# A change to a kernel

A Trainium2 kernel in Tile. Each change is traced through the code before it is run; then its result is given, and at the end why.

## The inputs

From the reference program:

~~~python
D_MODEL = 1024
BATCH = 1
SEQ = 512
DEPTH = 1
DEC_BATCH = 1
DEC_SEQ = 64
PAST_LEN = 1024
CHUNK = 64
EPS = 1e-6
D_FF = 4096
SSD_HEADS = 16
SSD_HEAD_DIM = 64
SSD_WIDTH = SSD_HEADS * SSD_HEAD_DIM
SSD_GROUPS = 4
SSD_STATE = 128
SSD_CONV = 4
SSD_CONV_DIM = SSD_WIDTH + 2 * SSD_GROUPS * SSD_STATE
ATT_HEADS = 8
ATT_HEAD_DIM = 64
ATT_WIDTH = ATT_HEADS * ATT_HEAD_DIM
ATT_LEFT_CHUNKS = 8
ATT_PAST = ATT_LEFT_CHUNKS * CHUNK
REL_CLIP = 128
MLSTM_HEADS = 4
MLSTM_HEAD_DIM = 128
MLSTM_WIDTH = MLSTM_HEADS * MLSTM_HEAD_DIM
IN_SIZES = (SSD_WIDTH, SSD_CONV_DIM, SSD_HEADS,
            ATT_WIDTH, ATT_WIDTH, ATT_WIDTH,
            MLSTM_WIDTH, MLSTM_WIDTH, MLSTM_WIDTH, MLSTM_WIDTH, MLSTM_HEADS, MLSTM_HEADS,
            3 * D_MODEL)
IN_DIM = sum(IN_SIZES)
kernel_name = "hybrid_streaming_ssd_band_mlstm_step"
~~~

The reference program's inputs, by name, type and shape:

~~~text
x_prompt: float32 [1, 512, 1024]
x_sample: float32 [1, 64, 1024]
cache_attn_k: float32 [1, 1, 512, 8, 64]
cache_attn_v: float32 [1, 1, 512, 8, 64]
state_ssd: float32 [1, 1, 16, 64, 128]
state_ssd_conv: float32 [1, 1, 3, 2048]
state_mlstm_c: float32 [1, 1, 4, 128, 128]
state_mlstm_n: float32 [1, 1, 4, 128]
state_mlstm_m: float32 [1, 1, 4]
norm_ffn1: float32 [1, 1024]
w_ffn1_in: float32 [1, 1024, 8192]
w_ffn1_out: float32 [1, 4096, 1024]
norm_mix: float32 [1, 1024]
w_in: float32 [1, 1024, 9752]
ssd_conv_w: float32 [1, 4, 2048]
ssd_conv_b: float32 [1, 2048]
ssd_dt_bias: float32 [1, 16]
ssd_a_log: float32 [1, 16]
ssd_d: float32 [1, 16]
ssd_norm: float32 [1, 1024]
attn_rel_bias: float32 [1, 257, 8]
mlstm_gate_bias: float32 [1, 8]
mlstm_norm: float32 [1, 512]
w_proj_ssd: float32 [1, 1024, 1024]
w_proj_attn: float32 [1, 512, 1024]
w_proj_mlstm: float32 [1, 512, 1024]
w_out: float32 [1, 1024, 1024]
norm_ffn2: float32 [1, 1024]
w_ffn2_in: float32 [1, 1024, 8192]
w_ffn2_out: float32 [1, 4096, 1024]
final_norm: float32 [1024]
~~~

## The kernel

This version passes the check below. Parts that the changes do not touch are left out, as marked.

~~~python
from collections import deque
from contextlib import ExitStack, contextmanager, nullcontext
from functools import partial
import numpy as np
import concourse.bass as bass
import concourse.tile as tile
from concourse import mybir
from concourse.masks import make_identity
F32 = mybir.dt.float32
F32R = mybir.dt.float32r
AF = mybir.ActivationFunctionType
ALU = mybir.AluOpType
AX = mybir.AxisListType
T = 576
TP = 512
HALVES = ((0, 256), (256, 320))
CH = [(0, 128), (128, 128), (256, 128), (384, 128), (512, 64)]
NB = 51
NS = 123
FH = 288
NPLAIN = 4
BUFS = {"g": 9, "t": 5, "P": 4, "Q": 2, "bias": 2}
FBUFS = {"P": 5, "g": 5, "s": 3}
WBUFS = {"wr": 5, "wx": 4, "wy": 2, "ph": 6, "pl": 6}
PBUFS = {"s": 2, "x": 2, "v": 1}
NWARM = 14
AHEAD = 5
EVAC = 300
NGATES = {10: 0, 11: 4}
STAY = (8, 9, 10, 11)
ORDER = [(c[0], int(c[1])) for c in "a0 a1 m0 s0 a2 a3 s1 m1 s2 m2 s3 m3".split()]
TC = {"schedule_with_timeline_sim": True}
C_G1, C_GM, C_GS, C_G2, C_GF = 0, 8, 16, 24, 32
C_D = 40
C_CW = 48
C_CB = 112
C_ML = 128
C_GB = 132
C_AL = 183
C_M0 = 134
C_CS = 135
C_N = 203
O_Z, O_X, O_B, O_C, O_DT = 0, 1024, 2048, 2560, 3072
O_AQ, O_AK, O_AV = 3088, 3600, 4112
O_MQ, O_MK, O_MV, O_MO, O_MI, O_MF = 4624, 5136, 5648, 6160, 6672, 6676
O_GS, O_GA, O_GM = 6680, 7704, 8728
class Rows(list):
    def __getitem__(self, at):
        p, k, t = at
        return super().__getitem__(k)[p, t]
class Hybrid:
    def __init__(self, ctx, tc, I, O):
        self.tc, self.nc, self.I, self.O = tc, tc.nc, I, O
        self.op = None
        self.stay = {}
        self.plan = []
        self.splan = []
        self.ahead = {}
        self.pin = {}
        self.b_i = 0
        self.jobs, self.gap, self.side = deque(), 0, iter(())
        nc = self.nc
        self.const = ctx.enter_context(tc.tile_pool(name="const", bufs=1))
        self.dram = ctx.enter_context(tc.tile_pool(name="scr", bufs=1, space=bass.MemoryType.DRAM))
        c = self.const
        self.R1 = c.tile([128, 8, T], F32, name="R1")
        self.rs = c.tile([128, T], F32, name="rs")
        self.small = ctx.enter_context(tc.tile_pool(name="small", bufs=8, reuse_waits="tile"))
        self.wt = ctx.enter_context(tc.tile_pool(name="wt", bufs=1, reuse_waits="tile"))
        self.xs = self.dram.tile([128, 8, T], F32, name="xs")
        self.ys = [self.dram.tile([128, T], F32, name=f"ys{i}") for i in range(16)]
        self.gs = [self.dram.tile([128, T], F32, name=f"gs{i}") for i in range(24)]
        self.scr = self.dram.tile([24, T], F32, name="scr_rows")
    @contextmanager
    def pools(self, name, **which):
        with ExitStack() as s:
            for n, kw in which.items():
                kw = kw or {}
                setattr(self, n, s.enter_context(self.tc.tile_pool(name=name + n, bufs=1, reuse_waits="tile", **kw)))
            yield
    PS = dict(space=bass.MemoryType.PSUM)
    def operand_tiles(self, pool):
        TG, ops = {}, {}
        for group in ((self.T_X1,), (self.T_X4,), (self.T_X3, self.T_A11), (self.T_A22,), (self.T_A21, self.T_X2)):
            n = len(group)
            hl = [pool.tile([128, n, 4, FH], F32R, name=f"T{p}{n}{group[0]}") for p in "HL"]
            TG[group[0]] = hl
            for i, t in enumerate(group):
                ops[t] = [v[:, i, :, :] for v in hl]
        return TG, ops
    def pair_of(self, pool, shape, names):
        return [pool.tile(shape, F32R, name=n) for n in names]
    @contextmanager
    def ffn_phase(self, name):
        with self.wide(name), self.pools(name, tp=None, wp=None):
            self.mixer = False
            self.TG, self.T = self.operand_tiles(self.tp)
            self.hidden = ExitStack()
            self.hidden_tiles(name)
            yield
            self.hidden.close()
    @contextmanager
    def wide(self, name):
        with self.pools(name, acc=self.PS, psp=self.PS):
            self.pbufs = {"x": 2}
            self.banks, self.bank_i = 6, 0
            yield
    def hidden_tiles(self, name):
        self.hidden.close()
        self.hidden.enter_context(self.pools(name, yp=dict(side="right"), qp=dict(side="right")))
        self.sqp = self.qp, {"na": 1, "sq": 2}
        self.YH, self.YL = self.pair_of(self.yp, [128, 8, T], ("YH", "YL"))
    def t(self, tag, shape=(128, T)):
        pool = self.gp if tag == "g" else self.fp
        return pool.tile(list(shape), F32, name=tag, tag=tag, bufs=BUFS[tag])
    def P(self, shape=(128, T)):
        pool, bufs = (self.fp, BUFS["P"]) if self.mixer else (self.wp, FBUFS["P"])
        return pool.tile(list(shape), F32, name="P", tag="P", bufs=bufs)
    def Q(self, shape=(128, 5, 128)):
        return self.fp.tile(list(shape), F32, name="Q", tag="Q", bufs=BUFS["Q"])
    def unit(self, shape, tag, bufs):
        return self.fp.tile(list(shape), F32, name=tag, tag=tag, bufs=bufs)
    def b(self, step, r0):
        i = 2 + self.b_i % 2 * 3
        self.b_i += 1
        self.nc.scalar.dma_start(self.R1[:, i:i + 2, :], self.rows(r0, 128, step))
        return [self.R1[:, i + j, :] for j in range(3)]
    def bank(self):
        i = self.bank_i % self.banks
        self.bank_i += 1
        return self.acc.tile([128, 512], F32, name="acc", tag=f"acc{i}", bufs=1)
    def half_bank(self, i):
        return self.acc.tile([128, 512], F32, name="acc", tag=f"acc{i}", bufs=1)[:, :FH]
    def ps(self, tag):
        return self.psp.tile([128, 512], F32, name="ps_" + tag, tag=tag, bufs=self.pbufs[tag])
    def squares(self, tag):
        pool, bufs = self.sqp
        if pool is self.op:
            return self.op.tile([128, T], F32, name=bufs[tag], tag=bufs[tag], bufs=2)[:, :320]
        if pool is self.wp:
            o = self.ring("wr") if tag == "na" else pool.tile([128, T], F32, name="g", tag="g", bufs=FBUFS["g"])
            return o[:, :320]
        return pool.tile([128, 320], F32, name=tag, tag=tag, bufs=bufs[tag])
    def sm(self):
        return self.small.tile([128, 8], F32, name="sm", tag="sm")
    def setup(self):
        nc, c = self.nc, self.const
        self.cst = c.tile([128, C_N], F32, name="cst")
        self.ones = c.tile([128, 128], F32, name="ones")
        nc.gpsimd.memset(self.ones, 1.0)
        self.mhalf = c.tile([128, 1], F32, name="mhalf")
# ... lines 152 to 154 left out
        for _ in range(NWARM):
            nc.tensor.matmul(warm[:, :128], self.ones, self.ones, start=True, stop=True)
        self.ident = c.tile([128, 128], F32, name="ident")
        make_identity(nc, self.ident)
        self.mask = c.tile([128, 128], F32, name="mask")
        nc.gpsimd.affine_select(out=self.mask, in_=self.ones, compare_op=ALU.is_ge, fill=0.0,
                                base=0, pattern=[[1, 128]], channel_multiplier=-1)
        self.zero = c.tile([128, 3], F32, name="zero")
        nc.gpsimd.memset(self.zero, 0.0)
    def weights(self, desc):
        nc = self.nc
        if desc in self.ahead:
            return self.ahead.pop(desc)
        i = len(self.plan)
        self.plan.append(desc)
        out = []
        for c in range(0, 1024, 512):
            w = self.ring("wr")
            nc.sync.dma_start(w, self.I["wblk"][i][:, c:c + 512])
            out.append(self.parts(w))
        return out
    def ring(self, tag, dt=F32, shape=(128, 512)):
        pool = self.gp if tag == "wy" else self.wt
        return pool.tile(list(shape), dt, name=tag, tag=tag, bufs=WBUFS[tag])
    def parts(self, src):
        n = src.shape[1]
        return self.split(src, self.ring("ph", F32R)[:, :n], self.ring("pl", F32R)[:, :n])
    def col(self, name, n0):
        return (name, 0, 1024, n0, 128), [(0, 128, 8)]
    def matmuls(self, ps, h, parts, c0, step, nk, xh, xl, k0):
        nc = self.nc
        a, n = HALVES[h]
        for k in range(nk):
            o = k * step + c0
            hi, lo = parts[o // 512]
            wsl = slice(o % 512, o % 512 + 128)
            for i, (wt, xx) in enumerate(((hi, xh), (hi, xl), (lo, xh))):
                nc.tensor.matmul(ps[:, :n], wt[:, wsl], xx[:, k0 + k, a:a + n],
                                 start=(k == 0 and i == 0), stop=(k == nk - 1 and i == 2))
    def gemm(self, tiles, xh, xl, k0=0, half_major=False, order=(0, 1)):
# ... lines 195 to 207 left out
        for desc, outs in tiles:
            wt = self.weights(desc)
            for c0, evac in outs:
                for h in range(2):
# ... lines 212 to 214 left out
                    evac(h, ps[:, :n], slice(a, a + n))
    def split(self, src, hi, lo):
        self.nc.scalar.copy(hi, src)
        self.nc.vector.tensor_tensor(lo, src, hi.bitcast(F32), op=ALU.subtract)
        return hi, lo
    def sumsq(self, x, k, h, acc, first=None):
        nc = self.nc
        a, n = HALVES[h]
        if first is True or first is None and k == 0:
            nc.scalar.activation(acc[:, :n], x[:, k, a:a + n], AF.Square)
            return
        sq = self.squares("sq")
        nc.scalar.activation(sq[:, :n], x[:, k, a:a + n], AF.Square)
        nc.vector.tensor_tensor(acc[:, :n], acc[:, :n], sq[:, :n], op=ALU.add)
    def rsqrt(self, r, src, m, scale, eps=1e-6):
        nc = self.nc
        first = nc.vector.tensor_scalar(r[:, :m], src, scale, eps, op0=ALU.mult, op1=ALU.add)
        second = nc.gpsimd.tensor_tensor(r[:, :m], r[:, :m], self.mhalf.broadcast_to([128, m]), op=ALU.pow)
        return first.ins, second.ins
    def total(self, sqs, n, pt):
        for c in range((n + 127) // 128):
            L = min(128, n - c * 128)
            for i, sq in enumerate(sqs):
                last = self.nc.tensor.matmul(pt[:L, c:c + 1], sq[:, c * 128:c * 128 + L], self.ones[:, 0:1],
                                             start=(i == 0), stop=(i == len(sqs) - 1))
        return last.ins
    def spread(self, pt, n):
        nc = self.nc
        r = self.sm()
        m = n // 128
        first = self.rsqrt(r, pt[:, :m], m, 1.0 / 1024)
        if n % 128:
            nc.vector.tensor_scalar(r[:64, m:m + 1], pt[:64, m:m + 1], 1.0 / 1024, 1e-6, op0=ALU.mult, op1=ALU.add)
            nc.gpsimd.tensor_tensor(r[:64, m:m + 1], r[:64, m:m + 1], self.mhalf[:64], op=ALU.pow)
        ps = self.ps("x")
        for c in range((n + 127) // 128):
            L = min(128, n - c * 128)
            nc.tensor.matmul(ps[:, c * 128:c * 128 + L], r[:L, c:c + 1].broadcast_to([L, 128]), self.ident[:L, :L],
                             start=True, stop=True)
        return ps, first
    def scaled(self, x, g0, hi, lo, k, sl, tile=False):
        nc = self.nc
        g = self.cst[:, g0 + k:g0 + k + 1]
        x = x if tile else x[:, k, sl]
        nc.scalar.activation(hi[:, k, sl], x, AF.Copy, scale=g)
        nc.vector.scalar_tensor_tensor(lo[:, k, sl], x, g, hi[:, k, sl].bitcast(F32),
                                       op0=ALU.mult, op1=ALU.subtract)
    def norm(self, x, g0, hi, lo):
        nc = self.nc
        with self.tc.high_priority(offset=1500):
            for h, (a, n) in enumerate(HALVES):
                sl = slice(a, a + n)
                acc = self.squares("na")
                for k in range(8):
                    self.scaled(x, g0, hi, lo, k, sl)
                    self.sumsq(x, k, h, acc)
                pt = self.ps("x")
                self.total([acc], n, pt)
                nc.scalar.copy(self.rs[:, sl], self.spread(pt, n)[0][:, :n])
    def norm_first(self, x, g0, hi, lo, pin):
        nc, tc = self.nc, self.tc
        after = []
        for h, (a, n) in enumerate(HALVES):
            sl = slice(a, a + n)
            sq = self.s0.tile([128, 8, n], F32, name="sq0", tag=f"sq{h}")
            pt = self.ps("x")
            with ExitStack() as order:
                for i in after:
                    order.enter_context(tc.issue_after(i))
                for k in range(8):
                    self.scaled(x, g0, hi, lo, k, sl)
                    nc.gpsimd.tensor_tensor(sq[:, k, :], x[:, k, sl], x[:, k, sl], op=ALU.mult)
                    if k:
                        nc.vector.tensor_tensor(sq[:, 0, :], sq[:, 0, :], sq[:, k, :], op=ALU.add)
                with tc.high_priority(offset=1500):
                    last = self.total([sq[:, 0, :]], n, pt)
                    if h == 0:
                        self.pin[pin] = last
                    ps, after = self.spread(pt, n)
                    nc.scalar.copy(self.rs[:, sl], ps[:, :n])
    def norm_out(self, x, g0, out):
        nc = self.nc
        with self.tc.high_priority(offset=1500):
            for h in (1, 0):
                a, n = HALVES[h]
                sl = slice(a, a + n)
                acc = self.squares("na")
                pt = self.ps("x")
                for k in range(8):
                    if h == 0 and k == 7:
                        sq = self.squares("sq")
                        nc.scalar.activation(sq[:, :n], x[:, k, sl], AF.Square)
                        self.total([acc, sq], n, pt)
                    else:
                        self.sumsq(x, k, h, acc)
                    nc.scalar.activation(x[:, k, sl], x[:, k, sl], AF.Copy, scale=self.cst[:, g0 + k:g0 + k + 1])
                if h:
                    self.total([acc], n, pt)
                    ps, _ = self.spread(pt, n)
                    rb = self.rs[:, :320]
                    nc.scalar.copy(rb, ps[:, :n])
                else:
                    r = self.sm()
                    self.rsqrt(r, pt[:, :2], 2, 1.0 / 1024)
        tr = [self.bank() for _ in range(4)]
        for k in range(8):
            for c in range(2):
                nc.tensor.transpose(tr[2 * c + k // 4][:, (k % 4) * 128:(k % 4 + 1) * 128],
                                    x[:, k, c * 128:(c + 1) * 128], self.ident)
        for i in range(4):
            o = self.ring("wr")
            if i % 2:
                nc.vector.tensor_scalar(o, tr[i], r[:, i // 2:i // 2 + 1], None, op0=ALU.mult)
            else:
                nc.scalar.activation(o, tr[i], AF.Copy, scale=r[:, i // 2:i // 2 + 1])
            eng = nc.sync if i % 2 else nc.scalar
            eng.dma_start(out[0][i // 2 * 128:(i // 2 + 1) * 128, i % 2 * 512:(i % 2 + 1) * 512], o)
        a, n = HALVES[1]
        sl = slice(a, a + n)
        for k in range(8):
            eng = nc.gpsimd if k % 2 else nc.vector
            eng.tensor_tensor(x[:, k, sl], x[:, k, sl], rb, op=ALU.mult)
            if k % 4 == 3:
                nc.sync.dma_start(out[1].rearrange("(k p) t -> p k t", p=128)[:, k - 3:k + 1, :], x[:, k - 3:k + 1, sl])
    def operands(self, x, g0, kk):
        nc = self.nc
        put = lambda src, t: self.split(src, *(v[:, :, kk, :] for v in self.TG[t]))
        buf = lambda tag: self.op.tile([128, 2, FH], F32, name=tag, tag=tag, bufs=2)
        b1, b2 = buf("xk"), buf("xk")
        for xk, k in ((b1, kk), (b2, kk + 4)):
            nc.vector.scalar_tensor_tensor(xk.rearrange("p h t -> p (h t)"), x[:, k, :],
                                           self.cst[:, g0 + k:g0 + k + 1], self.rs, op0=ALU.mult, op1=ALU.mult)
        put(b1[:, 0:1, :], self.T_X4)
        put(b2[:, 1:2, :], self.T_X1)
        d1 = buf("xd")
        nc.vector.tensor_tensor(d1, b1, b2[:, 1:2, :].broadcast_to([128, 2, FH]), op=ALU.subtract)
        put(d1, self.T_X3)
        d2 = buf("xd")
        nc.vector.tensor_tensor(d2[:, 0, :], b1[:, 1, :], b1[:, 0, :], op=ALU.subtract)
        nc.vector.tensor_tensor(d2[:, 1, :], b2[:, 0, :], b1[:, 0, :], op=ALU.subtract)
        put(d2, self.T_A21)
        d3 = buf("xd")[:, 0:1, :]
        nc.vector.tensor_tensor(d3, b2[:, 1:2, :], b2[:, 0:1, :], op=ALU.subtract)
        put(d3, self.T_A22)
    T_X3, T_A11, T_A21, T_X2, T_A22, T_X4, T_X1 = range(7)
    def fetch_sums(self, desc):
        nc = self.nc
        i = len(self.splan)
        self.splan.append(desc)
        w = desc[4] * 128
        src = self.I["sblk"][i].rearrange("p (q c) -> p q c", q=4)[:, :, :w]
        x12 = self.ring("wx", shape=(128, 2, 512))[:, :, :w]
        nc.sync.dma_start(x12, src[:, 0:2, :])
        return {"x12": x12, "src": src}, lambda: nc.gpsimd.dma_start(x12, src[:, 1:3, :], accum_op=ALU.add)
    def fetch(self, raw):
        for q in (2, 3, 0) if self.mixer else (0, 2, 3):
            raw[q] = self.ring("wr")[:, :raw["src"].shape[2]]
            self.nc.sync.dma_start(raw[q], raw["src"][:, q, :])
    def operand(self, raw, t):
        x12 = raw["x12"]
        add = lambda o, one, two: self.nc.gpsimd.tensor_tensor(o, one, two, op=ALU.add)
        if not self.mixer:
            if t in (self.T_X3, self.T_X4):
                add(x12[:, 0, :], x12[:, 0, :], raw[2 if t == self.T_X3 else 3])
            x3 = x4 = x12[:, 0, :]
        else:
            if t in (self.T_X3, self.T_X4) and "x3" not in raw:
                raw["x3"], raw["x4"] = self.ring("wy"), self.ring("wy")
                add(raw["x3"], x12[:, 0, :], raw[2])
                add(raw["x4"], raw["x3"], raw[3])
            x3, x4 = raw.get("x3"), raw.get("x4")
        return self.parts({self.T_X1: x12[:, 0, :], self.T_X2: x12[:, 1, :], self.T_X3: x3, self.T_X4: x4,
                           self.T_A11: raw[0], self.T_A22: raw[2], self.T_A21: raw[3]}[t])
    def stream(self, seq, order, banks):
        uses = [(n - d, t) for n in range(len(seq) + 1) for d, t in order if 0 <= n - d < len(seq)]
        raw, ops, st, begin = {}, {}, {}, {}
        def make(n, t):
            for m in range(n, min(n + 3, len(seq))):
                if m not in raw:
                    raw[m], begin[m] = self.fetch_sums(seq[m][0])
                if m in begin and (m < n + 2 or t == self.T_X3):
                    begin.pop(m)()
                if m < n + 2 and 0 not in raw[m]:
                    self.fetch(raw[m])
            ops[n, t] = self.operand(raw[n], t)
        for i, (n, t) in enumerate(uses):
            for u in uses[(i + AHEAD if i else 0):i + AHEAD + 1]:
                make(*u)
            _, moving, on = seq[n]
            o = st.setdefault(n, {})
            first = t in (self.T_X1, self.T_X4, self.T_A11)
            if first:
                o[t] = self.half_bank(banks(n)[t])
            ps = o[{self.T_X4: self.T_X4, self.T_A21: self.T_X4, self.T_A11: self.T_A11}.get(t, self.T_X1)]
            self.product(ps, ops.pop((n, t)), moving[t], first)
            with nullcontext() if self.mixer else self.tc.high_priority(offset=EVAC):
                on(t, ps)
            if t == self.T_X2:
                del raw[n], st[n]
    def pairs(self, seq):
        nc = self.nc
        order = ((0, self.T_X1), (0, self.T_A11), (1, self.T_A22), (0, self.T_X4), (0, self.T_X3), (1, self.T_X2),
                 (0, self.T_A21))
        H = (slice(0, FH), slice(FH, T))
        def tmp(ps, scale):
            o = self.gp.tile([128, FH], F32, name="uv", tag="uv", bufs=4)
            with self.tc.high_priority(offset=EVAC):
                nc.scalar.activation(o, ps, AF.Copy, scale=scale)
            return o
        def emit(ps, scale, other=None, op=None):
            def go(dst, a=0, b=FH, func=None):
                with self.tc.high_priority(offset=EVAC):
                    if other is None:
                        nc.scalar.activation(dst, ps[:, a:b], func or AF.Copy, scale=scale)
                        return
                    nc.vector.scalar_tensor_tensor(dst, ps[:, a:b], scale, other[:, a:b], op0=ALU.mult, op1=op)
                if func:
                    nc.scalar.activation(dst, dst, func)
            return go
        def pair(tiles, done):
            ((name, c1), s1, put1), ((_, c2), s2, put2) = tiles
            o = {}
            def on(t, ps):
                if t == self.T_X1:
                    o["v"] = tmp(ps, s1)
                elif t == self.T_X4:
                    o["m6"] = tmp(ps, s2)
                elif t == self.T_A11:
                    put1(1, H[1], emit(ps, s1, o["v"], ALU.add))
                elif t == self.T_X3:
                    o["u"] = tmp(ps, s2)
                elif t == self.T_A21:
                    put2(1, H[1], emit(ps, s2, o["u"], ALU.subtract))
                elif t == self.T_A22:
                    put2(0, H[0], emit(ps, -s2, o["m6"], ALU.add))
                else:
                    put1(0, H[0], emit(ps, s1))
                    if done:
                        done()
            return (name, 0, c1, c2, 4), self.T, on
        self.stream([pair(*p) for p in seq], order, lambda n: {self.T_X1: n % 2, self.T_X4: 2, self.T_A11: 2})
    def tick(self):
        next(self.side, None)
        if self.gap:
            self.gap -= 1
        while not self.gap and self.jobs:
            gap = next(self.jobs[0], None)
            if gap is None:
                self.jobs.popleft()
            else:
                self.gap = gap
    def drain(self):
        for _ in self.side:
            pass
        for job in self.jobs:
            for _ in job:
                pass
        self.jobs.clear()
    def plain(self, tiles, half_major=False):
        def evac(scale, put):
            def go(h, ps, sl):
                def emit(dst, a=0, b=None, func=None):
                    b = ps.shape[1] if b is None else b
                    self.nc.vector.scalar_tensor_tensor(dst, ps[:, a:b], scale, self.rs[:, sl.start + a:sl.start + b],
                                                        op0=ALU.mult, op1=ALU.mult)
                    if func:
                        self.nc.scalar.activation(dst, dst, func)
                put(h, sl, emit)
            return go
        self.gemm([((name, 0, 1024, c, 128), [(0, evac(scale, put))]) for (name, c), scale, put in tiles],
                  self.XH, self.XL, half_major=half_major)
    def product(self, ps, ops, moving, start):
        self.tick()
        hi, lo = ops
        th, tl = moving
        nk = hi.shape[1] // 128
        for kk in range(nk):
            wsl = slice(kk * 128, (kk + 1) * 128)
            for i, (wt, xx) in enumerate(((hi, th), (hi, tl), (lo, th))):
                self.nc.tensor.matmul(ps, wt[:, wsl], xx[:, kk, :], start=(start and kk == 0 and i == 0),
                                      stop=(kk == nk - 1 and i == 2), skip_group_check=True)
    def swiglu(self, done):
        nc = self.nc
        s = {}
        def on(t, ps):
            if t == self.T_X1:
                s["g"] = self.wp.tile([128, 2, FH], F32, name="g", tag="g", bufs=FBUFS["g"])
                nc.scalar.copy(s["g"][:, 1, :], ps)
            elif t == self.T_A11:
                nc.vector.tensor_tensor(s["g"][:, 1, :], ps, s["g"][:, 1, :], op=ALU.add)
            elif t in (self.T_X3, self.T_X4):
                s[t] = self.P((128, FH))
                nc.scalar.copy(s[t], ps)
            elif t == self.T_A22:
                a = s[self.T_X4]
                nc.vector.tensor_tensor(a, a, ps, op=ALU.subtract)
                nc.scalar.activation(a, a, AF.Silu)
            elif t == self.T_A21:
                a = s[self.T_X3]
                nc.vector.tensor_tensor(a, ps, a, op=ALU.subtract)
                nc.scalar.activation(a, a, AF.Silu)
                nc.gpsimd.tensor_tensor(s["g"][:, 1, :], s["g"][:, 1, :], a, op=ALU.mult)
            else:
                nc.vector.tensor_tensor(s["g"][:, 0, :], ps, s[self.T_X4], op=ALU.mult)
                done(s["g"])
        return on
    def residual(self, x, m, done):
        parts = {self.T_X1: (0, 1, 0.5), self.T_A11: (0, 1, 0.5), self.T_X3: (1, 1, -0.5), self.T_X4: (1, 0, 0.5),
                 self.T_A22: (1, 0, -0.5), self.T_A21: (1, 1, 0.5), self.T_X2: (0, 0, 0.5)}
        def on(t, ps):
            e, h, scale = parts[t]
            o = x[:, 2 * m + e, h * FH:(h + 1) * FH]
            self.nc.vector.scalar_tensor_tensor(o, ps, scale, o, op0=ALU.mult, op1=ALU.add)
            if t == self.T_X2 and done:
                done()
        return on
    def hidden_operands(self, kk, b1, b2):
        nc = self.nc
        put = lambda src, t: self.split(src, *(v[:, kk, :] for v in self.T2[t]))
        sub = lambda o, one, two: nc.vector.tensor_tensor(o, one, two, op=ALU.subtract)
        (b11, b12), (b21, b22) = ((b[:, 0, :], b[:, 1, :]) for b in (b1, b2))
        put(b22, self.T_X1)
        yield 1
        for t, b in ((self.T_A11, b12), (self.T_X3, b11)):
            d = self.P((128, FH))
            sub(d, b, b22)
            put(d, t)
            yield 1
        put(b11, self.T_X4)
        yield 1
        for t, one, two in ((self.T_A22, b22, b21), (self.T_A21, b12, b11), (self.T_X2, b21, b11)):
            sub(one, one, two)
            put(one, t)
            yield 1
    def rest(self, k, h):
        return [v[:, 3, :] for v in self.T2[(self.T_X1, self.T_A11, self.T_X4, self.T_A22)[2 * k + h]]]
    def hidden_parts(self, k, g):
        for h in range(2):
            self.split(g[:, h, :], *self.rest(k, h))
            yield 1
    def ffn(self, x, g0, win, wout, name, last=(0, 1)):
        nc = self.nc
        rs = self.rs
        def evac_a(box):
            def go(h, ps, sl):
                s = self.op.tile([128, 320], F32, name="s", tag="s", bufs=FBUFS["s"])
                n = ps.shape[1]
                nc.vector.tensor_tensor(s[:, :n], ps, rs[:, sl], op=ALU.mult)
                nc.scalar.activation(s[:, :n], s[:, :n], AF.Silu)
                nc.gpsimd.tensor_tensor(s[:, :n], s[:, :n], rs[:, sl], op=ALU.mult)
                box[h] = s
            return go
        def evac_b(box):
            def go(h, ps, sl):
                n = ps.shape[1]
                if h == 0:
                    box["g"] = self.wp.tile([128, 2, FH], F32, name="g", tag="g", bufs=FBUFS["g"])
                g = box["g"].rearrange("p h t -> p (h t)")
                nc.vector.tensor_tensor(g[:, sl], ps, box[h][:, :n], op=ALU.mult)
            return go
        def evac_o(ot):
            def go(h, ps, sl):
                nc.vector.scalar_tensor_tensor(x[:, ot, sl], ps, 0.5, x[:, ot, sl], op0=ALU.mult, op1=ALU.add)
            return go
        def at(c, j):
            return (8 * c + (j if c == 3 and j > 5 else j % 2 * (3 if c == 3 else 4) + j // 2)) * 128
        boxes = [{} for _ in range(NPLAIN)]
        tiles = []
        for j, box in enumerate(boxes):
            tiles.append(((win, 0, 1024, at(0, j), 128), [(0, evac_a(box))]))
            tiles.append(((win, 0, 1024, 4096 + at(0, j), 128), [(0, evac_b(box))]))
        with self.pools(name, op=None):
            self.gemm(tiles[:3], self.YH, self.YL, half_major=True)
# ... lines 588 to 591 left out
        def second_tiles():
            self.hidden.close()
            self.hidden.enter_context(self.pools(name, yp=dict(side="right")))
            _, self.T2 = self.operand_tiles(self.yp)
        second_tiles()
        got, free = {}, [True]
        def flush():
            if not free[0]:
                return
            for c, j in sorted(got):
                if c == 3 and j > 5:
                    self.jobs.append(self.hidden_parts(j - 6, got.pop((c, j))))
                elif j % 2 == 0 and (c, j + 1) in got:
                    self.jobs.append(self.hidden_operands(j // 2, got.pop((c, j)), got.pop((c, j + 1))))
                    if j == 6:
                        free[0] = False
        def unit(c, j):
            def done(g):
                got[c, j] = g
                flush()
            return (win, 0, 4096 + at(c, j), at(c, j), 4), self.T, self.swiglu(done)
        def out(c, m):
            def done():
                free[0] = True
                flush()
            return ((wout, 1024 * c, 256 * m, 256 * m + 128, 3 if c == 3 else 4), self.T2,
                    self.residual(x, m, done if m == 3 else None))
        for j, box in enumerate(boxes):
            got[0, j] = box["g"]
        flush()
        seq = [unit(0, j) for j in range(NPLAIN, 8)]
        for c in range(1, 4):
            seq += [unit(c, j) for j in range(2)] + [out(c - 1, m) for m in range(4)] + [unit(c, j) for j in range(2, 8)]
        seq += [out(3, m) for m in range(4)]
        order = ((0, self.T_X1), (1, self.T_A22), (0, self.T_A11), (1, self.T_A21), (0, self.T_X3), (1, self.T_X2),
                 (0, self.T_X4))
        self.stream(seq, order, lambda n: {self.T_X1: n % 3, self.T_A11: 3, self.T_X4: 4 + n % 2})
        self.drain()
        wt = {}
        for n, halves in [(n, (0, 1)) for n in range(6)] + [(n, (h,)) for h in last for n in (6, 7)]:
            m = n // 4
            if m not in wt:
                wt[m] = self.weights((wout, 3840, 256, m * 512, 512))
            for h in halves:
                ps = self.bank()[:, :FH]
                for k, (hi, lo) in enumerate(wt[m]):
                    th, tl = self.rest(k, h)
                    wsl = slice(n % 4 * 128, n % 4 * 128 + 128)
                    for i, (w, t) in enumerate(((hi, th), (hi, tl), (lo, th))):
                        nc.tensor.matmul(ps, w[:, wsl], t, start=(k == 0 and i == 0), stop=(k == 1 and i == 2))
                evac_o(n)(h, ps, slice(h * FH, (h + 1) * FH))
        self.sqp = self.wp, None
    def gates(self, pre):
        nc, TM = self.nc, self.TM
        view = lambda i, w: self.R1[:, i, 0:5 * w].rearrange("p (c w) -> p c w", w=w)
        X, u, d, p, q = view(1, 24), view(2, 20), view(3, 20), view(4, 20), view(5, 20)
        nc.gpsimd.memset(X[64:128, 4, :], 0.0)
        ps = self.ps("x")
        for c, (a, n) in enumerate(CH):
            nc.tensor.transpose(ps[:n, c * 24:(c + 1) * 24], pre[0:24, a:a + n], self.ident[0:24, 0:24])
# ... lines 652 to 654 left out
        S = X[:, :, 0:20]
# ... lines 656 to 677 left out
        ps = self.ps("x")
# ... lines 679 to 685 left out
        ps, ps2 = self.ps("x"), self.ps("s")
# ... lines 687 to 694 left out
        ms = self.small.tile([128, 8], F32, name="ms", tag="ms", bufs=1)
# ... lines 696 to 711 left out
        mo = self.small.tile([128, 2], F32, name="mo", tag="mo", bufs=1)
# ... lines 713 to 718 left out
        ps = self.ps("x")
# ... lines 720 to 723 left out
    def rows(self, r0, n, step=0):
        return bass.AP(self.scr.tensor, self.scr.offset + r0 * T, [[0, n]] + [[step * T, 2]] * bool(step) + [[1, T]])
    def attn_gemm(self, i):
        nc = self.nc
        out, count = {}, {}
        def put(then):
            def go(h, sl, emit):
                if then not in out:
                    out[then] = self.t("g")
                emit(out[then][:, sl])
                count[then] = count.get(then, 0) + 1
                if count[then] == 2 and then != "q":
                    nc.sync.dma_start(self.O[then][i * 128:(i + 1) * 128, :], out[then])
            return go
        tiles = [(("w_in", O_AQ + i * 128), 0.125, put("q")),
                 (("w_in", O_AK + i * 128), 1.0, put("k")), (("w_in", O_AV + i * 128), 1.0, put("v"))]
        return tiles, out
    def tok_major(self, src, dst, c0=0, s0=512):
        nc = self.nc
        ps = self.ps("x")
        for c in range(4):
            nc.tensor.transpose(ps[:, c * 128:(c + 1) * 128], src[:, c * 128:(c + 1) * 128], self.ident)
        with self.tc.high_priority(offset=EVAC):
            nc.scalar.copy(dst[:, 0:4, c0:c0 + 128], ps.rearrange("p (c f) -> p c f", f=128))
        ps2 = self.ps("x")
        nc.tensor.transpose(ps2[0:64, 0:128], src[:, s0:s0 + 64], self.ident)
        with self.tc.high_priority(offset=EVAC):
            nc.vector.tensor_copy(dst[0:64, 4, c0:c0 + 128], ps2[0:64, 0:128])
    def attn(self, i, t):
        nc = self.nc
        q, kT, vT = t["q"], t["k"], t["v"]
        H = (slice(0, 64), slice(64, 128))
# ... lines 756 to 772 left out
        def scaled(P, nk, total):
            r = self.sm()
            nc.vector.reciprocal(r[:, 0:1], total)
            nc.scalar.activation(P[:, :nk], P[:, :nk], AF.Copy, scale=r[:, 0:1])
        def turned(P, nk):
            PT = self.Q()
            for k0 in range(0, nk, 512):
                pt = self.ps("x")
                n = min(512, nk - k0)
                L = min(n, 128)
# ... lines 783 to 824 left out
        for c in range(4):
            PT = [turned(P, 128 * (c + 1)) for P in Ps]
# ... lines 827 to 835 left out
        PT = turned(Ps[0], 576)
# ... lines 837 to 848 left out
        def put(key, func=None):
            def go(hf, sl, emit):
                if key not in out:
                    out[key] = self.t("g")
                emit(out[key][:, sl], func=func)
            return go
        tiles = [(("w_in", off + h * 128), sc, put(d, f))
                 for off, d, sc, f in ((O_MK, "k", 128 ** -0.5, None), (O_MV, "v", 1.0, None), (O_MQ, "q", 1.0, None),
                                       (O_MO, "o", 0.5, AF.Tanh))]
        return tiles, out
    def ml(self, h, t):
        nc = self.nc
        q, k, v, o = t["q"], t["k"], t["v"], t["o"]
        nmB, eiB, _ = self.b(4, 16 + h)
# ... lines 863 to 872 left out
        D = self.P()
# ... lines 874 to 895 left out
        C = None
        for c, (a, n) in enumerate(CH):
            if c == 4:
                C = C0
# ... lines 900 to 914 left out
            C = C2
# ... lines 916 to 978 left out
        def zed(j, col):
            return ("w_in", col), 1.0, lambda h, sl, emit: emit(self.R1[:, j, sl])
        tiles = [conv("B", 8 + g, O_B + g * 128), conv("C", 12 + g, O_C + g * 128),
                 conv("x0", 2 * g, O_X + g * 256), conv("x1", 2 * g + 1, O_X + g * 256 + 128),
                 zed(0, O_Z + g * 256), zed(1, O_Z + g * 256 + 128)]
        return tiles, out
    def ssd(self, g, t):
# ... lines 986 to 992 left out
        last = nc.scalar.activation(self.R1[:, 0, :], self.R1[:, 0, :], AF.Silu)
# ... lines 994 to 1000 left out
        ps = self.ps("s")
# ... lines 1002 to 1006 left out
        ps = self.ps("s")
# ... lines 1008 to 1013 left out
        for j in range(2):
# ... lines 1015 to 1078 left out
            D = self.cst[:, C_D + 2 * g + j:C_D + 2 * g + j + 1]
# ... lines 1080 to 1096 left out
            R = self.R1[:, j, :]
# ... lines 1098 to 1106 left out
    def ssd_norm(self):
        self.nc.sync.dma_start(self.O["co"], self.co)
        yield 2
        for (a, n), acc in zip(HALVES, self.ss):
            pt = self.ps("x")
            self.total([acc], n, pt)
            yield 1
            self.nc.scalar.copy(self.rs[:, a:a + n], self.spread(pt, n)[0][:, :n])
            yield 1
    def merge_gates(self, i):
        nc = self.nc
        def put(n):
            box = []
            def go(h, sl, emit):
                if not box:
                    box.append(self.t("g"))
                emit(box[0][:, sl], func=AF.Tanh)
                box.append(h)
                if n in STAY:
                    self.stay[n] = box[0]
                elif len(box) == 3:
                    nc.sync.dma_start(self.gs[n], box[0])
            return go
        return [(("w_in", O_GS + n * 128), 0.5, put(n)) for n in (2 * i, 2 * i + 1)]
    def merge(self):
        nc, tc = self.nc, self.tc
        def rows():
            return [Rows(self.mp.tile([128, T], F32R, name=f"Y{v}", tag=f"{v}{i}", bufs=1) for i in range(8)) for v in "HL"]
        ys = [self.mp.tile([128, T], F32, name="y", tag="y", bufs=4) for _ in range(4)]
        YH, YL = rows()
        merged = self.mp.tile([128, 8, T], F32, name="merged")
        ZH, ZL = [Rows(self.xp.tile([128, T], F32R, name=f"Z{v}{i}") for i in range(8)) for v in "HL"]
        def load(src, eng=nc.gpsimd):
            y = ys.pop() if ys else self.mp.tile([128, T], F32, name="y", tag="y", bufs=4)
            eng.dma_start(y, src)
            return y
        gates = deque((8 * b + n) for b in (1, 2, 0) for n in range(8))
        loaded = deque()
        def fill(n):
            while gates and len(loaded) < n:
                i = gates.popleft()
                if i in STAY:
                    y = self.stay[i]
                else:
                    y = self.t("g")
                    self.last = nc.gpsimd.dma_start(y, self.gs[i]).ins
                loaded.append((i, y))
        def put(n, branch):
            box = {}
            def go(h, ps, sl):
                if not box:
                    i, box["t"] = loaded.popleft()
                    assert i == 8 * branch + n
                    fill(5)
                t = box["t"][:, sl]
                o = merged[:, n, sl] if branch == 1 else t
                nc.vector.scalar_tensor_tensor(o, t, 1.0, ps, op0=ALU.add, op1=ALU.mult)
                if branch != 1:
                    nc.gpsimd.tensor_tensor(merged[:, n, sl], merged[:, n, sl], t, op=ALU.add)
            return go
        def heads(*which, eng=nc.gpsimd):
            for i in which:
                y = load(self.ys[i], eng)
                if i < 4:
                    self.split(y, YH[:, i, :], YL[:, i, :])
                else:
                    self.scaled(y, C_ML - 4, YH, YL, i, slice(0, T), tile=True)
        def half(branch, which):
            w = ("w_proj_attn", "w_proj_mlstm")[branch - 1]
            for m in which:
                self.gemm([((w, 0, 512, m * 256, 256), [(e * 128, put(2 * m + e, branch)) for e in range(2)])],
                          YH, YL, k0=4 * branch - 4)
        def ssd(which):
            for k in which:
                y = load(self.ys[8 + k])
                nc.vector.scalar_tensor_tensor(y, y, self.cst[:, C_GS + k:C_GS + k + 1], self.rs,
                                               op0=ALU.mult, op1=ALU.mult)
                self.split(y, ZH[:, k, :], ZL[:, k, :])
        with tc.high_priority(offset=1500):
# ... lines 1186 to 1196 left out
        tiles = [(("w_proj_ssd", 0, 1024, n * 128, 128), [(0, put(n, 0))]) for n in range(8)]
# ... lines 1198 to 1203 left out
        XH, XL = rows()
# ... lines 1205 to 1208 left out
        def res(n):
            def go(h, ps, sl):
                nc.vector.scalar_tensor_tensor(self.R1[:, n, sl], ps, 0.5, self.R1[:, n, sl], op0=ALU.mult, op1=ALU.add)
            return go
        tiles = [(("w_out", 0, 1024, n * 128, 128), [(0, res(n))]) for n in range(8)]
# ... lines 1214 to 1216 left out
    def run(self):
# ... lines 1218 to 1240 left out
        with self.pools("m", gp=dict(side="right")):
            with self.pools("m", tp=None):
                self.TG, self.T = self.operand_tiles(self.tp)
                self.co = self.gp.tile([128, 16, 6], F32, name="co")
                self.TM = self.gp.tile([128, 5, 128], F32, name="TM")
# ... lines 1246 to 1254 left out
    def branches(self, x):
# ... lines 1256 to 1269 left out
            def put_gate(h, sl, emit):
                emit(pre[:, sl])
                nc.vector.tensor_scalar(pre[:, sl], pre[:, sl], self.cst[:, C_GB:C_GB + 1], None, op0=ALU.add)
            self.plain([(("gate", 0), 1.0, put_gate)])
        with self.pools("m", acc=self.PS, psp=self.PS, fp=None):
            self.pbufs = PBUFS
            self.sqp = self.fp, {"sq": 2}
            na = self.fp.tile([128, T], F32, name="sumsq")
            self.ss = [na[:, a:a + n] for a, n in HALVES]
            def queue(n):
                self.jobs.append(units[ORDER[n][0]][1](ORDER[n][1], got[ORDER[n]][1]))
                if n == len(ORDER) - 1:
                    self.jobs.append(self.ssd_norm())
# ... lines 1283 to 1286 left out
            gates = iter((0, 1, 2, 3, 8, 9, 10, 11, 6, 7, 4, 5))
            for n in range(2, len(ORDER)):
                for u in ORDER[n:n + 2]:
                    if u not in got:
                        got[u] = units[u[0]][0](u[1])
                tiles = got[ORDER[n]][0]
                if len(tiles) % 2:
                    tiles = tiles + [got[ORDER[n + 1]][0].pop()]
                seq += [(tiles[j:j + 2], None) for j in range(0, len(tiles), 2)]
                seq[-1] = (seq[-1][0], partial(queue, n))
                seq += [(self.merge_gates(next(gates)), None) for _ in range(NGATES.get(n, 1))]
            self.pairs(seq)
            self.drain()
_INS = {"xT": (1024, T), "wblk": (NB, 128, 1024), "sblk": (NS, 128, 2048), "cst": (128, C_N), "bias": (128, 8, 256), "ckT": (512, 512),
        "cv": (512, 512), "s0": (128, 1024), "mc0": (4, 128, 129)}
_OUTS = {"y0": (256, 1024), "y1": (1024, T - 256), "k": (512, T), "v": (512, T), "s": (2, 128, 1024), "co": (128, 16, 6),
         "c": (2, 4, 128, 129), "m": (4, 2)}
def build(tc, I, O):
    with ExitStack() as ctx:
        k = Hybrid(ctx, tc, I, O)
        k.run()
    return k.plan, k.splan
def pack(plans, inp):
    plan, splan = plans
    a = {k: np.asarray(v) for k, v in inp.items()}
    f32 = np.float32
# ... lines 1313 to 1315 left out
                              "w_ffn2_in", "w_ffn2_out")}
    gate = np.zeros((1024, 128), f32)
    gate[:, 0:16] = w["w_in"][:, O_DT:O_DT + 16]
    gate[:, 16:20] = w["w_in"][:, O_MF:O_MF + 4]
    gate[:, 20:24] = w["w_in"][:, O_MI:O_MI + 4]
    w["gate"] = gate
    wb = np.empty((NB, 128, 1024), f32)
    for i, (n, r0, nr, c0, ncol) in enumerate(plan):
        blk = w[n][r0:r0 + nr, c0:c0 + ncol]
        wb[i] = blk.reshape(nr // 128, 128, ncol).transpose(1, 0, 2).reshape(128, 1024)
    out["wblk"] = wb
    sb = np.zeros((NS, 128, 4, 4, 128), f32)
    for i, (n, r0, c1, c2, nk) in enumerate(splan):
        r1 = r0 + nk * 128
        for q, (c, r) in enumerate(((c1, r0), (c1, r1), (c2, r1), (c2, r0))):
            sb[i, :, q, :nk] = w[n][r:r + nk * 128, c:c + 128].reshape(nk, 128, 128).transpose(1, 0, 2)
    out["sblk"] = sb.reshape(NS, 128, 2048)
    cst = np.zeros((128, C_N), f32)
    for c, n in ((C_G1, "norm_ffn1"), (C_GM, "norm_mix"), (C_GS, "ssd_norm"), (C_G2, "norm_ffn2")):
        cst[:, c:c + 8] = a[n][0].reshape(8, 128).T
    cst[:, C_GF:C_GF + 8] = a["final_norm"].reshape(8, 128).T
    cst[:, C_D:C_D + 8] = np.repeat(a["ssd_d"][0], 64).reshape(8, 128).T
    cst[:, C_CW:C_CW + 64] = a["ssd_conv_w"][0].reshape(4, 16, 128).transpose(2, 1, 0).reshape(128, 64)
    cst[:, C_CB:C_CB + 16] = a["ssd_conv_b"][0].reshape(16, 128).T
    cst[:, C_ML:C_ML + 4] = a["mlstm_norm"][0].reshape(4, 128).T
    cst[0:16, C_GB] = a["ssd_dt_bias"][0]
    cst[16:20, C_GB] = a["mlstm_gate_bias"][0, 4:]
    cst[20:24, C_GB] = a["mlstm_gate_bias"][0, :4]
    cst[:, C_AL:C_AL + 16] = a["ssd_a_log"][0]
    cst[0:4, C_M0] = a["state_mlstm_m"][0, 0]
    cst[:, C_CS:C_CS + 48] = a["state_ssd_conv"][0, 0].reshape(3, 16, 128).transpose(2, 1, 0).reshape(128, 48)
    out["cst"] = cst
    idx = np.minimum(np.arange(128)[:, None] - np.arange(256)[None, :] + 256, 256)
    tab = a["attn_rel_bias"][0]
    out["bias"] = np.ascontiguousarray(tab[idx.clip(0)].transpose(0, 2, 1))
    out["ckT"] = np.ascontiguousarray(a["cache_attn_k"][0, 0].reshape(512, 512).T)
    out["cv"] = np.ascontiguousarray(a["cache_attn_v"][0, 0].reshape(512, 512))
    out["s0"] = np.ascontiguousarray(a["state_ssd"][0, 0].reshape(1024, 128).T)
    out["mc0"] = np.ascontiguousarray(np.concatenate([a["state_mlstm_c"][0, 0], a["state_mlstm_n"][0, 0][:, :, None]], axis=2))
    return out
def unpack(r):
    y1, k, v = (np.ascontiguousarray(r[n].T) for n in ("y1", "k", "v"))
    y = np.concatenate([r["y0"], y1], axis=0)
    res = [y[:TP].reshape(1, TP, 1024), y[TP:].reshape(1, 64, 1024)]
    for i, sl in enumerate((slice(0, TP), slice(TP, T))):
        n = sl.stop - sl.start
        res += [k[sl].reshape(1, 1, n, 8, 64), v[sl].reshape(1, 1, n, 8, 64),
                r["s"][i].T.reshape(1, 1, 16, 64, 128),
                r["co"][:, :, 3 * i:3 * i + 3].transpose(2, 1, 0).reshape(1, 1, 3, 2048),
                r["c"][i, :, :, :128].reshape(1, 1, 4, 128, 128), r["c"][i, :, :, 128].reshape(1, 1, 4, 128),
                r["m"][:, i].reshape(1, 1, 4)]
    return tuple(np.ascontiguousarray(x) for x in res)
def kernel(**inputs):
    import concourse.bacc as bacc
    from concourse.bass_utils import run_bass_kernel_spmd
    nc = bacc.Bacc("TRN2", target_bir_lowering=False, num_devices=1, dynamic_dma_scratch_size=8192)
    I = {k: nc.dram_tensor("in_" + k, s, F32, kind="ExternalInput").ap() for k, s in _INS.items()}
    O = {k: nc.dram_tensor("out_" + k, s, F32, kind="ExternalOutput").ap() for k, s in _OUTS.items()}
    with tile.TileContext(nc, **TC) as tc:
        plan = build(tc, I, O)
    arrays = {"in_" + k: v for k, v in pack(plan, inputs).items()}
    r = run_bass_kernel_spmd(nc, [arrays], core_ids=[0]).results[0]
    return unpack({k: r["out_" + k] for k in _OUTS})
~~~

## The check

Each version is built for the chip and then run in the instruction-level simulator with its race detector on. The run must end, and the outputs must be finite and agree with the reference within bounds. A version can fail by a data race, a semaphore race, a deadlock, NaN or inf, wrong values, a read of memory that it has not written, or a refusal by the build. The simulator fills memory that was never written with NaN and refuses most reads of bytes that still belong to an earlier tile. Tile gives a tile its slot at its first write; tiles of one tag take their slots in the order in which the code first writes them, while other ready work may be reordered; a deadlock over slots is found when the kernel is built.

## Change 1, to the kernel above

~~~diff
--- before.py
+++ after.py
@@ -310,9 +310,7 @@
                     nc.scalar.activation(x[:, k, sl], x[:, k, sl], AF.Copy, scale=self.cst[:, g0 + k:g0 + k + 1])
                 if h:
                     self.total([acc], n, pt)
-                    ps, _ = self.spread(pt, n)
-                    rb = self.rs[:, :320]
-                    nc.scalar.copy(rb, ps[:, :n])
+                    rb = self.spread(pt, n)[0][:, :n]
                 else:
                     r = self.sm()
                     self.rsqrt(r, pt[:, :2], 2, 1.0 / 1024)
@@ -332,8 +330,7 @@
         a, n = HALVES[1]
         sl = slice(a, a + n)
         for k in range(8):
-            eng = nc.gpsimd if k % 2 else nc.vector
-            eng.tensor_tensor(x[:, k, sl], x[:, k, sl], rb, op=ALU.mult)
+            nc.vector.tensor_tensor(x[:, k, sl], x[:, k, sl], rb, op=ALU.mult)
             if k % 4 == 3:
                 nc.sync.dma_start(out[1].rearrange("(k p) t -> p k t", p=128)[:, k - 3:k + 1, :], x[:, k - 3:k + 1, sl])
     def operands(self, x, g0, kk):
@@ -599,6 +596,8 @@
             if not free[0]:
                 return
             for c, j in sorted(got):
+                if c == 3:
+                    self.jobs.append(iter((2,)))
                 if c == 3 and j > 5:
                     self.jobs.append(self.hidden_parts(j - 6, got.pop((c, j))))
                 elif j % 2 == 0 and (c, j + 1) in got:
@@ -610,36 +609,42 @@
                 got[c, j] = g
                 flush()
             return (win, 0, 4096 + at(c, j), at(c, j), 4), self.T, self.swiglu(done)
-        def out(c, m):
+        def rest(m, n):
+            w = self.ring("wr")
+            if m % 2 == 0:
+                self.tail = len(self.plan)
+                self.plan.append((wout, 3840, 256, m * 256, 512))
+            nc.sync.dma_start(w, self.I["wblk"][self.tail][:, m % 2 * 512:m % 2 * 512 + 512])
+            hi, lo = self.parts(w)
+            banks = deque((n % 3, (n + 2) % 3, 3, 4 + n % 2))
+            for e, h in ((0, 0), (0, 1), (1, 0), (1, 1)) if m < 3 else [(e, h) for h in last for e in range(2)]:
+                ps = self.half_bank(banks.pop())
+                for k in range(2):
+                    th, tl = self.rest(k, h)
+                    wsl = slice(k * 256 + e * 128, k * 256 + e * 128 + 128)
+                    for i, (w, t) in enumerate(((hi, th), (hi, tl), (lo, th))):
+                        nc.tensor.matmul(ps, w[:, wsl], t, start=(k == 0 and i == 0), stop=(k == 1 and i == 2))
+                evac_o(2 * m + e)(h, ps, slice(h * FH, (h + 1) * FH))
+        def out(c, m, n=None):
             def done():
+                if c == 3:
+                    rest(m, n)
+                    return
                 free[0] = True
                 flush()
             return ((wout, 1024 * c, 256 * m, 256 * m + 128, 3 if c == 3 else 4), self.T2,
-                    self.residual(x, m, done if m == 3 else None))
+                    self.residual(x, m, done if m == 3 or c == 3 else None))
         for j, box in enumerate(boxes):
             got[0, j] = box["g"]
         flush()
         seq = [unit(0, j) for j in range(NPLAIN, 8)]
         for c in range(1, 4):
             seq += [unit(c, j) for j in range(2)] + [out(c - 1, m) for m in range(4)] + [unit(c, j) for j in range(2, 8)]
-        seq += [out(3, m) for m in range(4)]
+        seq += [out(3, m, len(seq) + m) for m in range(4)]
         order = ((0, self.T_X1), (1, self.T_A22), (0, self.T_A11), (1, self.T_A21), (0, self.T_X3), (1, self.T_X2),
                  (0, self.T_X4))
         self.stream(seq, order, lambda n: {self.T_X1: n % 3, self.T_A11: 3, self.T_X4: 4 + n % 2})
         self.drain()
-        wt = {}
-        for n, halves in [(n, (0, 1)) for n in range(6)] + [(n, (h,)) for h in last for n in (6, 7)]:
-            m = n // 4
-            if m not in wt:
-                wt[m] = self.weights((wout, 3840, 256, m * 512, 512))
-            for h in halves:
-                ps = self.bank()[:, :FH]
-                for k, (hi, lo) in enumerate(wt[m]):
-                    th, tl = self.rest(k, h)
-                    wsl = slice(n % 4 * 128, n % 4 * 128 + 128)
-                    for i, (w, t) in enumerate(((hi, th), (hi, tl), (lo, th))):
-                        nc.tensor.matmul(ps, w[:, wsl], t, start=(k == 0 and i == 0), stop=(k == 1 and i == 2))
-                evac_o(n)(h, ps, slice(h * FH, (h + 1) * FH))
         self.sqp = self.wp, None
     def gates(self, pre):
         nc, TM = self.nc, self.TM
@@ -1322,6 +1327,9 @@
     wb = np.empty((NB, 128, 1024), f32)
     for i, (n, r0, nr, c0, ncol) in enumerate(plan):
         blk = w[n][r0:r0 + nr, c0:c0 + ncol]
+        if nr == 256:
+            wb[i] = blk.reshape(2, 128, 2, 256).transpose(1, 2, 0, 3).reshape(128, 1024)
+            continue
         wb[i] = blk.reshape(nr // 128, 128, ncol).transpose(1, 0, 2).reshape(128, 1024)
     out["wblk"] = wb
     sb = np.zeros((NS, 128, 4, 4, 128), f32)
~~~

### Trace

1. The hunks, in order.
- `norm_out`, first hunk: the ScalarE copy into `self.rs[:, :320]` goes; `rb` becomes the PSUM tile of tag "x" (bufs 2) returned by `spread`.
- `norm_out`, second hunk: all eight multiplies by `rb` go to VectorE.
- `flush`: a job `iter((2,))` is queued for each entry of `got` with c == 3.
- `ffn`: new `rest(m, n)`: one "wr" slot, one "ph"/"pl" pair, plan entries, four `half_bank` tiles, `self.rest(k, h)` reads, `evac_o`; called from `done` of each `out(3, m)`.
- The tail loop after `drain()` goes.
- `pack`: a new layout for blocks with `nr == 256`.

2. `rb` in PSUM. Do the two "x" slots suffice? h=1: `pt` takes slot A, the `ps` of `spread` slot B. h=0: `pt` needs A, released once the rsqrt of h=1 has read it; h=0 calls only `self.rsqrt`, no third tile. The transposes use `self.bank()`, tags acc0..5. B stays live until the last multiply and nobody waits for it. `spread` with n=320 writes c=0,1 (128 columns each) and c=2 (L=64, columns 256:320), all 128 partitions, so `[:, :320]` is written. The Trainium skill, "PSUM — Partial Sum Buffer", allows VectorE one PSUM tensor input and GpSimd none; the hunk removes GpSimd and `x` is in SBUF. Closed.

3. Plan count and layout. Old: two `weights` calls per ffn with `nr=256`. New: `plan.append` at m=0 and m=2, columns 0:512 and 512:1024; still two, so NB=51 holds. `blk.reshape(2,128,2,256)` is (k, p, mm, c); `transpose(1,2,0,3)` gives column mm*512 + k*256 + c. The DMA takes mm = m%2, and `wsl = k*256 + e*128` selects output column m*256 + e*128, matching `evac_o(2*m+e)`. Other printed descriptors have nr 1024 or 512. Indices agree.

4. When `done` fires. In `stream`, group g issues X1(g), A22(g-1), A11(g), A21(g-1), X3(g), X2(g-1), X4(g). `seq` has 4 + 3*12 = 40 items before the tail, so n = 40..43 and `len(seq)+m` is evaluated before the extension: correct. `done` of item n runs on X2(n), in group n+1, after X3(n+1) and before X4(n+1).

5. PSUM banks at that point, n=40. Pops from the right: 4+n%2 = 4, then 3, then (n+2)%3 = 0... here n%3 = 1, (n+2)%3 = 0, so the order is acc4, acc3, acc0, acc1. Live tiles: X1(40) in acc1 had its last product X2(40), already traced with its evacuation. X4(40) in acc4 ended at A21(40). acc3 ended at A11(41). acc0 belonged to item 39, finished. X1(41) holds acc2, not in the list. X4(41) later takes acc5. Each new tile waits only on reads traced earlier. n=43: acc5, acc3, acc0, acc1, with no later item. No slot cycle among banks.

6. Are `self.rest(k, h)` written before `rest(0, 40)` reads them? They come from `hidden_parts(0)` and `(1)`, queued at `done` of units (3,6) = item 38 and (3,7) = item 39. Job timing follows `tick`, called at the start of each `product`. A dummy job sets `gap = 2`; `hidden_operands` yields 7 times, `hidden_parts` twice. `free[0]` is set True by `out(2,3)`, item 33, on X2(33) in group 34. j == 6 with c == 3 takes the first branch, so it stays True.

7. Queue by hand; tick p of group g is g.p (1=X1, 2=A22, 3=A11, 4=A21, 5=X3, 6=X2, 7=X4).
- After 34.6: `got` has (3,0), (3,1): dummy, operands(0), and one more dummy for (3,1), since the sorted list still names it. 34.7 gap 2; 35.2 to 36.1 the seven steps; 36.2 dummy.
- After 35.6 (item 34 = (3,2)): one dummy, run at 36.4, cleared at 36.6.
- After 36.6 ((3,3)): dummy 36.7, operands(1) 37.2 to 38.1, dummy 38.2; the dummy from 37.6 runs 38.4, cleared 38.6.
- After 38.6 ((3,5)): dummy 38.7, operands(2) 39.2 to 40.1, dummy 40.2.
- After 39.6 ((3,6)): dummy at 40.4; at 40.6 `hidden_parts(0)` h=0, 40.7 h=1.
- After 40.6 ((3,7)): dummy at 41.1; `hidden_parts(1)` at 41.3 and 41.4.
`rest(0, 40)` is traced after 41.6, so all four slices [:, 3, :] are written first.

8. The delay raises another question: are the kk=2 moving operands traced before item 40 reads them? Put order in `hidden_operands(2)`: X1 39.2, A11 39.3, X3 39.4, X4 39.5, A22 39.6, A21 39.7, X2 40.1. Item 40 reads X1 at 40.1, A11 40.3, X3 40.5, X4 40.7, A22 41.2, A21 41.4, X2 41.6. Every write precedes its read. Overwrite of c=2 data at kk=0 starts at 35.2, after X2(33) at 34.6. Tag "g" (5 slots): at X1(39), tick 39.1, live are (3,4), (3,5), (3,6), (3,7): four.

9. Slots "ph"/"pl", 6 each. At use i, `make` has prepared uses up to i+5: with the current one, six pairs. At X2(n) the current pair is consumed by products already traced, so five are outstanding and `self.parts(w)` takes the sixth. The next `make` needs a slot while `rest`'s pair is in use, but its readers are traced earlier and do not depend on that slot; the five prepared pairs were written earlier. No cycle. "wr" (5): at item 40's X2, raw[41] has slice 0 consumed, 2 consumed by the prepared A22(41) and 3 by A21(41) being prepared; raw[42] holds three, fetched at X1(41). Outstanding: group 41 position 6 has prepared up to 42.4 = A21(41), so raw[41] is fully split; raw[42] holds three, minus A11(42) prepared at 42.3, so two. raw[43] is fetched on `make(42, ·)` (m < n+2), made at 42.1, already prepared: three more. That is five live: raw[42][2], raw[42][3], raw[43][0], [2], [3].

10. Step 9 leaves `rest(0, 40)` asking for a sixth "wr" slot. Can one be released? raw[42][2] is read by the `add` for X3(42) and by the split for A22(42); raw[42][3] by X4(42) and A21(42); raw[43][0] by the split for A11(43), use 43.3. All are traced after `rest`. The earliest release is raw[42][2] at the split for A22(42), use 43.2. That split writes a "ph" tile, and tiles of one tag are first written in code order: `rest`'s `hi` comes before it. `rest`'s `hi` is written by `scalar.copy(hi, src)` from `w`, which needs its DMA, which needs a "wr" slot. Every one of the five releases needs a later "ph" write. The cycle is closed.

11. Recount against the passing code: at `make(42, X1)`, `fetch(raw[43])` asks for three. Then live: raw[41][2], [3] (A22(41) at 42.2, A21(41) at 42.4 not yet made), raw[42]'s three, which is five already; raw[43]'s DMAs wait for slots freed by the splits of 42.2, 42.3, 42.4, which need only earlier "wr" tiles. After those three splits the live set is exactly the five of step 9, so `WBUFS["wr"] = 5` is consistent and has no spare. For `rest`, the `w` tile is first written after raw[43]'s three, in tag order.

12. A lesser point: the inner `for i, (w, t)` rebinds `w` after its last use, harmless. The removed tail took `self.bank()` tiles only; `self.sqp` is unchanged. Callers in `run` and part of `ffn` are left out.

13. Weighing. Steps 2 to 8 close. Steps 10 and 11 give a slot cycle between "wr" and "ph" at `rest(0, 40)`, independent of schedule, met in the first ffn. The build should report it as a deadlock over slots.

Verdict before the run: it deadlocks (chance of passing: 12 in 100).

### Result

The version deadlocked.

~~~text
DeadlockException: Deadlock detected!
Tile wx_8039 (needed by I-8040, InstDMACopy from kernel.py::364) is waiting for a slot of tag 'wx' (without tag= or offset=, a tile's tag is its name) of pool 'wt' (bufs=4); all of that tag's slots are held by wx_6449, wx_6590, wx_6744, wx_8030.
Tile wr_6929 (needed by I-6930, InstDMACopy from kernel.py::617) is waiting for a slot of tag 'wr' (without tag= or offset=, a tile's tag is its name) of pool 'wt' (bufs=5); all of that tag's slots are held by wr_6740, wr_6742, wr_6862, wr_6864, wr_6866.
If the tiles on a line above must be live at the same time, raise bufs= for their tag or give some of them another tag.
  line 1382, in kernel: with tile.TileContext(nc, **TC) as tc:
~~~

## Trying a fix

Steps 9 to 11 found this fault. `wr_6929`, asked for at line 617, is the `w` of `rest(0, 40)`; its five holders, `wr_6740` to `wr_6866`, are the outstanding `raw[42]` and `raw[43]` slices. The `wx_8039` line, at line 364, shows later fetches stuck behind it.

~~~diff
--- before.py
+++ after.py
@@ -611,5 +611,5 @@
             return (win, 0, 4096 + at(c, j), at(c, j), 4), self.T, self.swiglu(done)
         def rest(m, n):
-            w = self.ring("wr")
+            w = self.wp.tile([128, T], F32, name="g", tag="g", bufs=FBUFS["g"])[:, :512]
             if m % 2 == 0:
                 self.tail = len(self.plan)
~~~

Tag "g" of pool `wp` already holds 576 columns per slot, so 512 fit and no space is added. The last units' "g" tiles are read by jobs traced by 41.4, before `rest(0, 40)` after 41.6, so no slot waits on a later "ph" write. The "ph"/"pl" pair still takes the sixth slot, freed by traced products. The remaining risk is a second fault in the queue timing or in left-out lines, which the build stop hid. Chance of passing: 86 in 100.

The patched version passed the check.

The pass confirms that taking the weight tile of `rest` from `tag="g"` removes the slot cycle; the patched version was not run on a chip. The patch cures the fault for the check and keeps the rest of the change. What it gives up is room in "g", which the weight tiles now share with the units and, through `squares`, with `norm_out`. The other hunks passed together with it, so none is proven alone.

## Why change 1 failed

The deciding rule is the check's: a tile gets its slot at its first write, and tiles of one tag are first written in code order. So the `hi` of `rest` stood ahead of every "ph" tile whose split could have released a "wr" slot. The "ph" link comes from the code; the message does not name it.

In the kernel before the change, the tail's two `self.weights` calls came only after `self.drain()`, behind every split of the stream.

On a chip. The build stops while the instructions are being ordered, so no program exists and nothing reaches a chip.

The trace in hindsight. Steps 9 and 10 decided it, and the recount holds.

Step 12 is false in "took `self.bank()` tiles only": the removed tail also called `self.weights` twice, taking four "wr" tiles and four "ph"/"pl" pairs, after `self.drain()`.

Step 13's "met in the first ffn" rested on the left-out `run`; the later wx_8030 and wx_8039 make it likely. Step 2's "nobody waits for it" also rested on `run`. The tick counts of steps 7 and 8 hold. The trace named no second fault, and the patched version met none.

To carry over. When a change adds a tile to a ring tag inside a loop that prepares operands ahead, count that tag's live tiles at the point of insertion. If the ring is full, follow each holder's last reader and check whether it, or anything that it waits for, needs the new tile or writes a tile that comes, in tag order, behind one fed by the new tile.
